# A change to a kernel

A Trainium2 kernel in Tile. Each change is traced through the code before it is run; then its result is given, and at the end why.

## The reference

~~~python
import jax, jax.numpy as jnp
from jax import lax
import numpy as np
D_MODEL = 1024
BATCH = 1
SEQ = 1024
DEPTH = 1
DEC_BATCH = 8
DEC_SEQ = 1
PAST_LEN = 8192
PAGE_SIZE = 128
D_A = D_MODEL
CHUNK = 128
N_GROUPS_A = D_A // CHUNK
GD_A = D_A // N_GROUPS_A
D_B = D_MODEL
POOL_WINDOWS = (2, 4, 8, 16)
N_GROUPS_B = len(POOL_WINDOWS)
GD_B = D_B // N_GROUPS_B
POOL_BUF = max(POOL_WINDOWS) - 1
PLE_DIM = 256
EPS = 1e-6
SPLITS = (D_A, 2 * D_A, 3 * D_A, 3 * D_A + D_B, 3 * D_A + 2 * D_B, 3 * D_A + 2 * D_B + D_MODEL)
D_IN = 3 * D_A + 2 * D_B + 2 * D_MODEL
kernel_name = "gated_chunk_gmlp_pool_hybrid_step"
def _rmsnorm(x, g):
    x32 = x.astype(jnp.float32)
    r = x32 * lax.rsqrt(jnp.mean(x32 * x32, axis=-1, keepdims=True) + EPS)
    return (r * g.astype(jnp.float32)).astype(x.dtype)
def _layernorm(x, g, b):
    x32 = x.astype(jnp.float32)
    mu = jnp.mean(x32, axis=-1, keepdims=True)
    xc = x32 - mu
    r = xc * lax.rsqrt(jnp.mean(xc * xc, axis=-1, keepdims=True) + EPS)
    return (r * g.astype(jnp.float32) + b.astype(jnp.float32)).astype(x.dtype)
def _chunk_spatial_mix(vn, w_s, b_s):
    bn, L, _ = vn.shape
    pad = (-L) % CHUNK
    vp = jnp.pad(vn, ((0, 0), (0, pad), (0, 0)))
    nc = (L + pad) // CHUNK
    vp = vp.reshape(bn, nc, CHUNK, N_GROUPS_A, GD_A)
    w = jnp.tril(w_s)
    s = jnp.einsum('hts,bcshd->bcthd', w, vp) + jnp.transpose(b_s)[None, None, :, :, None]
    return s.reshape(bn, nc * CHUNK, D_A)[:, :L]
def _pool_branch(xb, prev, pos0, w_lin, scale):
    bn, L, _ = xb.shape
    ext = jnp.concatenate([prev, xb], axis=1)
    e32 = ext.astype(jnp.float32)
    cs = jnp.concatenate([jnp.zeros_like(e32[:, :1]), jnp.cumsum(e32, axis=1)], axis=1)
    pos = pos0 + jnp.arange(L, dtype=jnp.int32)
    x32 = xb.astype(jnp.float32)
    outs = []
    for g, w in enumerate(POOL_WINDOWS):
        sl = slice(g * GD_B, (g + 1) * GD_B)
        win_sum = (cs[:, POOL_BUF + 1:POOL_BUF + 1 + L, sl]
                   - cs[:, POOL_BUF + 1 - w:POOL_BUF + 1 - w + L, sl])
        cnt = jnp.minimum(pos + 1, w).astype(jnp.float32)[None, :, None]
        outs.append(win_sum / cnt - x32[..., sl])
    pooled = jnp.stack(outs, axis=2).astype(xb.dtype)
    mixed = jnp.einsum('blgc,gcd->blgd', pooled, w_lin).reshape(bn, L, D_B) * scale
    return mixed, ext[:, -POOL_BUF:]
def _layer(h, p, prev_pool, pos0, pre_g, w_in, ln_g, ln_b, w_s, b_s, w_pool, pool_scale,
           w_pa, w_pb, w_out, post_g, w_ple, w_pg, ple_in_g, ple_out_g):
    L = h.shape[1]
    xn = _rmsnorm(h, pre_g)
    proj = jnp.einsum('bld,de->ble', xn, w_in)
    u, v, z_a, x_b, z_b, g_a, g_b = jnp.split(proj, SPLITS, axis=-1)
    u = jax.nn.gelu(u)
    vn = _layernorm(jax.nn.gelu(v), ln_g, ln_b)
    y_a = u * _chunk_spatial_mix(vn, w_s, b_s) * jax.nn.silu(z_a)
    pooled, new_pool = _pool_branch(x_b, prev_pool, pos0, w_pool, pool_scale)
    y_b = pooled * jax.nn.silu(z_b)
    m = (jax.nn.sigmoid(g_a) * jnp.einsum('ble,ed->bld', y_a, w_pa)
         + jax.nn.sigmoid(g_b) * jnp.einsum('ble,ed->bld', y_b, w_pb))
    h = h + _rmsnorm(jnp.einsum('bld,de->ble', m, w_out), post_g)
    e = jnp.einsum('blp,pd->bld', p, w_ple)
    gate = jax.nn.sigmoid(jnp.einsum('bld,de->ble', _rmsnorm(h, ple_in_g), w_pg))
    h = h + _rmsnorm(gate * e, ple_out_g)
    start = ((L - 1) // CHUNK) * CHUNK
    return h, vn[:, start:], new_pool
def setup_inputs(seed: int = 0) -> dict:
    key = jax.random.key(seed)
    ks = jax.random.split(key, 32)
    f32 = jnp.float32
    nrm = lambda k, shape, s: jax.random.normal(k, shape, f32) * s
    return {
        "x_prompt": nrm(ks[0], (BATCH, SEQ, D_MODEL), 1.0),
        "x_sample": nrm(ks[1], (DEC_BATCH, DEC_SEQ, D_MODEL), 1.0),
        "state_pool": nrm(ks[2], (DEPTH, DEC_BATCH, POOL_BUF, D_B), 1.0),
        "p_prompt": nrm(ks[3], (DEPTH, BATCH, SEQ, PLE_DIM), 1.0),
        "p_sample": nrm(ks[4], (DEPTH, DEC_BATCH, DEC_SEQ, PLE_DIM), 1.0),
        "pre_g": 1.0 + nrm(ks[5], (DEPTH, D_MODEL), 0.02),
        "w_in": nrm(ks[6], (DEPTH, D_MODEL, D_IN), D_MODEL ** -0.5),
        "ln_g": 1.0 + nrm(ks[7], (DEPTH, D_A), 0.02),
        "ln_b": nrm(ks[8], (DEPTH, D_A), 0.02),
        "w_s": nrm(ks[9], (DEPTH, N_GROUPS_A, CHUNK, CHUNK), CHUNK ** -0.5),
        "b_s": 1.0 + nrm(ks[10], (DEPTH, N_GROUPS_A, CHUNK), 0.02),
        "w_pool": nrm(ks[11], (DEPTH, N_GROUPS_B, GD_B, GD_B), GD_B ** -0.5),
        "pool_scale": 1.0 + nrm(ks[12], (DEPTH, D_B), 0.02),
        "w_pa": nrm(ks[13], (DEPTH, D_A, D_MODEL), D_A ** -0.5),
        "w_pb": nrm(ks[14], (DEPTH, D_B, D_MODEL), D_B ** -0.5),
        "w_out": nrm(ks[15], (DEPTH, D_MODEL, D_MODEL), D_MODEL ** -0.5),
        "post_g": 1.0 + nrm(ks[16], (DEPTH, D_MODEL), 0.02),
        "w_ple": nrm(ks[17], (DEPTH, PLE_DIM, D_MODEL), PLE_DIM ** -0.5),
        "w_pg": nrm(ks[18], (DEPTH, D_MODEL, D_MODEL), D_MODEL ** -0.5),
        "ple_in_g": 1.0 + nrm(ks[19], (DEPTH, D_MODEL), 0.02),
        "ple_out_g": 1.0 + nrm(ks[20], (DEPTH, D_MODEL), 0.02),
    }
def reference(x_prompt, x_sample, state_pool, p_prompt, p_sample, pre_g, w_in, ln_g, ln_b,
              w_s, b_s, w_pool, pool_scale, w_pa, w_pb, w_out, post_g, w_ple, w_pg,
              ple_in_g, ple_out_g):
    hp, hs = x_prompt, x_sample
    pv_list, pp_list, sv_list, sp_list = [], [], [], []
    for i in range(DEPTH):
        lw = (pre_g[i], w_in[i], ln_g[i], ln_b[i], w_s[i], b_s[i], w_pool[i], pool_scale[i],
              w_pa[i], w_pb[i], w_out[i], post_g[i], w_ple[i], w_pg[i], ple_in_g[i], ple_out_g[i])
        zero_prev = jnp.zeros((hp.shape[0], POOL_BUF, D_B), hp.dtype)
        hp, pv, pp = _layer(hp, p_prompt[i], zero_prev, 0, *lw)
        hs, sv, sp = _layer(hs, p_sample[i], state_pool[i], PAST_LEN, *lw)
        pv_list.append(pv); pp_list.append(pp); sv_list.append(sv); sp_list.append(sp)
    prompt_chunk_v = jnp.stack(pv_list)
    prompt_pool = jnp.stack(pp_list)
    sample_chunk_v = jnp.stack(sv_list)
    sample_pool = jnp.stack(sp_list)
    return (hp, hs, prompt_chunk_v, prompt_pool, sample_chunk_v, sample_pool)
_drawn_inputs = setup_inputs
def setup_inputs(seed=0):
    import zlib
    import numpy as np
    out = dict(_drawn_inputs(seed))
    spreads = {}
    factors = {'ln_g': 8.01,
     'ln_b': 8.462,
     'b_s': 33.898,
     'pool_scale': 23.579,
     'post_g': 13.128,
     'ple_in_g': 29.597,
     'ple_out_g': 19.795}
    for name, (base, spread) in spreads.items():
        noise = np.random.default_rng([zlib.crc32(name.encode()), seed]).standard_normal(out[name].shape)
        drawn = base * np.exp(spread * noise) if base else spread * noise
        out[name] = __import__('jax').numpy.asarray(drawn.astype(out[name].dtype))
    for name, factor in factors.items():
        out[name] = (out[name] * factor).astype(out[name].dtype)
    return out
~~~

## The kernel

This version passes the check below. Parts that the changes do not touch are left out, as marked.

~~~python
from contextlib import ExitStack
import concourse.bass as bass
import concourse.tile as tile
from concourse import mybir
from concourse._compat import with_exitstack
from concourse.masks import make_identity
F32 = mybir.dt.float32
F32R = mybir.dt.float32r
BF16 = mybir.dt.bfloat16
AF = mybir.ActivationFunctionType
ALU = mybir.AluOpType
P = 128
D = 1024
NB = D // P
SEQ = 1024
NS = 8
T = SEQ + NS
HALF = 512
QUART = 256
WIDE = T - HALF
QT = WIDE // 2
EPS = 1e-6
POOL_BUF = 15
FAST = (1, 1, 0, 1)
# ... lines 25 to 31 stand in the diff
SCRIPT = (('r', 0), ('n',), ('r', 1), ('p',), ('y',), ('r', 2), ('r', 3), ('x', 0), ('x', 1), ('b',), ('t',), ('r', 4), ('e', 2, 0), ('r', 5), ('e', 2, 1), ('e', 3, 0), ('m',), ('e', 3, 1), ('s',), ('r', 6))
MERGED = ((0, 'P1'), (1, 'P1'), (0, 'P2'), (1, 'P2'), (2, 'P1'), (2, 'P2'), (0, 'P7'), (0, 'P6'), (1, 'P7'), (1, 'P6'), (0, 'P5'), (0, 'P3'), (1, 'P5'), (1, 'P3'), (2, 'P7'), (2, 'P6'), (0, 'P4'), (1, 'P4'), (2, 'P5'), (2, 'P3'), (2, 'P4'))
LOADS = (('s',), ('w', 1), ('x', 4), ('x', 5), ('x', 6), ('x', 7), ('p',), ('q',))
HASTE = 8.0
# ... lines 36 to 41 left out
SLOTS = 46
AHEAD = 3
U0, V0, ZA0, XB0, ZB0, GA0, GB0 = (i * D for i in range(7))
class Op:
    def __init__(self, engine, seq, at, fixed):
        self.engine, self.seq, self.at, self.fixed = engine, seq, at, fixed
        self.calls, self.spent, self.busy, self.moved, self.table = [], [], 0.0, 0.0, 0
        self.before, self.after, self.names, self.fresh = set(), [], set(), set()
        self.late, self.ready, self.waits, self.patience = None, 0.0, 0, Planner.PATIENCE
        self.push = 0.0
class View:
    STEPS = ("rearrange", "bitcast", "unsqueeze", "to_broadcast")
    def __init__(self, name, model, steps=()):
        self.name, self.model, self.steps = name, model, steps
# ... lines 56 to 68 left out
        for step in self.steps:
# ... lines 70 to 72 left out
    def __init__(self, planner, engine):
        self.planner, self.engine = planner, engine
    def __getattr__(self, method):
        return lambda *args, **kwargs: self.planner.take(self.engine, method, args, kwargs)
class Planner:
    ENGINES = ("tensor", "vector", "scalar", "gpsimd", "sync")
# ... lines 79 to 82 left out
    def __init__(self, nc, slots, queues):
        self.nc, self.slots, self.queues = nc, slots, queues
        self.ops, self.seen, self.users, self.tags = [], {}, {}, {}
        self.makers, self.made, self.place = {}, {}, {}
        self.fixed, self.open, self.clock, self.patience = True, None, 0.0, self.PATIENCE
        self.push = 0.0
        for e in self.ENGINES:
            setattr(self, e, Taker(self, e))
# ... lines 91 to 93 left out
    def slot(self, name, model, make):
        self.tags[name], self.makers[name] = "slot", make
        return View(name, model)
# ... lines 97 to 110 left out
        row, parts = dims[0]
        first, start = divmod(start, row)
# ... lines 113 to 122 left out
    def run(ap):
        n = 1
        for s, m in reversed(list(ap.ap)[0 if bass.MemoryType.DRAM in str(ap.space) else 1 :]):
            if m == 1:
                continue
            if s != n:
                break
            n *= m
        return min(n * 4e-3, 4.0)
# ... lines 132 to 162 left out
            quick = quick and self.tags.get(reads[0].tensor.name) in (None, "slot")
# ... lines 164 to 200 left out
    def apart(self):
        self.open = None
    def wanted(self):
# ... lines 204 to 214 left out
        for op in self.ops:
            op.waits = len(op.before)
# ... lines 217 to 228 left out
        ready = {e: [] for e in self.ENGINES}
# ... lines 230 to 330 left out
):
    nc = tc.nc
    cpool = ctx.enter_context(tc.tile_pool(name="consts", bufs=1))
    spool = ctx.enter_context(tc.tile_pool(name="slots", bufs=1))
    small = ctx.enter_context(tc.tile_pool(name="small", bufs=20))
    dram = ctx.enter_context(tc.tile_pool(name="spill", bufs=1, space=bass.MemoryType.DRAM))
    accp = ctx.enter_context(tc.tile_pool(name="accp", bufs=1, space=bass.MemoryType.PSUM))
    bankp = ctx.enter_context(tc.tile_pool(name="bankp", bufs=2, space=bass.MemoryType.PSUM))
    plan = Planner(nc, SLOTS, {"bank": 2})
# ... lines 340 to 344 left out
    def slot(name, shape=(P, T), dt=F32):
        n_name[0] += 1
        name, n = f"{name}_{n_name[0]}", 1
        for d in shape[1:]:
            n *= d
        model = big.rearrange("p b t -> p (b t)")[:, :n].bitcast(dt)
        if len(shape) > 2:
            dims = "abc"[: len(shape) - 1]
            model = model.rearrange(f"p ({' '.join(dims)}) -> p {' '.join(dims)}", **dict(zip(dims, shape[1:])))
        return plan.slot(name, model, lambda i: spool.tile(list(shape), dt, tag=f"slot{i}", name=name, bufs=1))
    def sm(name):
        n_name[0] += 1
        return small.tile([P, 1], F32, tag="sm", name=f"{name}_{n_name[0]}")
    def banks(i):
        return one if i == 2 else [acc[i][:, q] for q in range(2)]
    def bank(name):
        n_name[0] += 1
        return plan.tile(bankp.tile([P, 512], F32, tag="bank", name=f"{name}_{n_name[0]}"), "bank")
    acc = [plan.tile(accp.tile([P, 2, 512], F32, tag=f"acc{i}", name=f"acc{i}"), "acc") for i in range(2)]
    one = [plan.tile(accp.tile([P, 512], F32, tag=f"one{i}", name=f"one{i}"), "acc") for i in range(2)]
    turns = {}
    def turn(key, things):
        turns[key] = turns.get(key, -1) + 1
        return things[turns[key] % len(things)]
    f32 = lambda ap: ap.bitcast(F32)
    def split(src, hi, lo):
        nc.scalar.activation(out=hi, in_=src, func=AF.Copy)
        nc.vector.tensor_tensor(out=lo, in0=src, in1=f32(hi), op=ALU.subtract)
    def dma(out, in_, by=None):
        (by or nc.sync).dma_start(out=out, in_=in_)
    def add(out, a, b):
        nc.vector.tensor_tensor(out=out, in0=a, in1=b, op=ALU.add)
    def sub(out, a, b):
        nc.vector.tensor_tensor(out=out, in0=a, in1=b, op=ALU.subtract)
# ... lines 379 to 386 left out
        nc.gpsimd.memset(rc[:, j : j + 1], 1.0 / (j + 1))
    none = cpool.tile([P, NS], F32, tag="none", name="none")
    nc.gpsimd.memset(none, 0.0)
    nc = plan
# ... lines 391 to 397 stand in the diff
            nc.vector.tensor_scalar(out=so_far[:n], in0=parts[-1][:n],
                                    scalar1=EPS if len(parts) == 1 else parts[0][:n], scalar2=None, op0=ALU.add)
            parts[:] = [so_far]
        parts.append(part)
    def rstd(parts, n=P, r=None):
        t, r = sm("ms"), sm("rstd") if r is None else r
        nc.vector.tensor_scalar(out=t[:n], in0=parts[-1][:n], scalar1=EPS if len(parts) == 1 else parts[0][:n],
                                scalar2=None, op0=ALU.add)
        nc.gpsimd.tensor_tensor(out=r[:n], in0=t[:n], in1=mhalf[:n], op=ALU.pow)
        return r
    def square_sum(src, n=P, bias=0.0, scratch=None):
# ... lines 409 to 416 left out
    def quarter(kp, j):
        both = big[:, 2 * kp : 2 * kp + 2, :].rearrange("p a t -> p (a t)")
        return (both[:, 2 * HALF :] if j else both[:, : 2 * HALF]).rearrange("p (k t) -> p k t", k=2)
    class Operand:
        QUARTERS = {"B11": (0, 0), "B12": (0, 1), "B21": (1, 0), "B22": (1, 1),
                    "T1": (0, 1), "T2": (0, 1), "T3": (0, 0), "T4": (1, 0)}
        def __init__(self, name, wide=WIDE):
            self.name, self.wide, self.parts = name, wide, {}
# ... lines 425 to 448 left out
        def at(self, what, k):
            return [part[:, k % 2, :] for part in self.parts[what, k // 2]]
    class Stored(Operand):
        ROWS = {"B11": ("b", 0, 0), "B21": ("b", 1, 0), "B22": ("b", 1, 1), "T2": ("low", 0, 0),
                "T1": ("low", 0, 1), "T4": ("high", 0, 0), "T3": ("high", 0, 1)}
        def __init__(self, name, b, low, high, wide=WIDE, free=None):
            super().__init__(name, wide)
            self.src, self.raw, self.free = {"b": b, "low": low, "high": high}, {}, free or {}
        def load(self, what):
            key, i, j = self.ROWS[what]
            first = self.wide if key == "low" else HALF
            c = slice(first, first + self.wide) if j else slice(0, first)
            for kk in range(2):
                r = (4 * i + 2 * kk) * P
                w = c.stop - c.start
                if what in self.free:
                    raw = self.free[what][:, kk * 2 * w : (kk + 1) * 2 * w].rearrange("p (k t) -> p k t", k=2)
                else:
                    raw = slot(f"{self.name}{what}", (P, 2, w))
                self.raw[what, kk] = raw
                dma(raw, self.src[key][r : r + 2 * P, c].rearrange("(k p) t -> p k t", p=P))
        def cut(self, what):
            for kk in range(2):
                split(self.raw.pop((what, kk)), *self.new(what, kk))
    def sums_of(lo, hi):
        a, b, c, d = lo[:, :HALF], lo[:, HALF:], hi[:, :HALF], hi[:, HALF:]
        sub(d, d, b)
        sub(b[:, :HALF], b[:, :HALF], a)
# ... lines 477 to 486 stand in the diff
            return self.raw[k][:, :, m * P : (m + 1) * P]
        def sums(self):
            if not self.kept:
                self.kept = [slot(f"{self.name}s", (P, 2, 4, P)) for _ in range(2)]
            return self.kept
        def prepare(self, what):
            w = slot(f"{self.name}w", (P, 2, 4, P), F32R)
            hi, lo = w[:, 0], w[:, 1]
            if what[0] == "A":
                split(self.quarter(int(what[1]) - 1, int(what[2]) - 1), hi, lo)
            elif what == "S2":
                s1, s4 = self.sums()
                add(s1[:, 0], self.quarter(1, 0), self.quarter(1, 1))
                sub(s1[:, 1], s1[:, 0], self.quarter(0, 0))
                sub(s4[:, 0], self.quarter(0, 1), s1[:, 1])
                split(s1[:, 1], hi, lo)
            elif what == "S3":
                s3 = self.sums()[1][:, 1]
                sub(s3, self.quarter(0, 0), self.quarter(1, 0))
                split(s3, hi, lo)
            else:
                split(self.sums()[0 if what == "S1" else 1][:, 0], hi, lo)
            self.ready[what] = hi, lo
    class Features:
        new = staticmethod(lambda wide: turn("wide", acc) if wide else turn("one", one))
        sums = (P, 2, WIDE)
        tail = True
        @staticmethod
        def view(ps, wide):
            return ps[:, :, :QT] if wide else ps
# ... lines 517 to 521 left out
        like = staticmethod(lambda t: t.rearrange("p (q t) -> p q t", q=2))
        cut = (slice(0, QT), slice(QT, HALF))
        bank = staticmethod(lambda ps, q: ps[:, q])
        @staticmethod
        def places():
            n = turn("pair", (0, 1))
            return one[n], one[1 - n], acc[0], acc[1]
    class Tokens:
        view = staticmethod(lambda ps, wide: ps)
        pieces = staticmethod(lambda ps, wide: [(ps, slice(0, HALF))])
        sums = (P, 2, HALF)
        tail = False
        like = staticmethod(lambda t: t)
        cut = (slice(0, HALF),)
        bank = staticmethod(lambda ps, q: ps)
        places = staticmethod(lambda: (acc[1][:, 0], one[1], one[0], acc[0][:, 0]))
# ... lines 538 to 541 left out
    class Turned(Weights):
        def __init__(self, pair, name):
            self.pair, self.name, self.ready, self.kept = pair, name, {}, None
        def fetch(self):
            pass
        def quarter(self, m, k):
            t = 2 * self.pair + m
            return big[:, 4 * k : 4 * k + 4, t * P : (t + 1) * P]
    def product(form, ps, weights, operand, what, first, last, again=False):
        plan.apart()
        wide = what not in ("B11", "B21", "T4")
        (wh, wl), early = weights, plan.clock < EARLY
        terms = [(k, i) for k in range(4) for i in range(3)]
        if early:
            terms = [(k, i) for kk in (0, 2) for ii in ((0, 1), (2,)) for k in (kk, kk + 1) for i in ii]
        for n, (k, i) in enumerate(terms):
            if early and n in (4, 6, 10):
                plan.apart()
            xh, xl = operand.at(what, k)
            w, x = ((wh, xh), (wl, xh), (wh, xl))[i] if early else ((wh, xh), (wh, xl), (wl, xh))[i]
            for o, c in form.pieces(ps, wide):
                nc.tensor.matmul(o, w[:, k, :], x[:, c], start=first and n == 0, stop=last and n == 11,
                                 skip_group_check=again)
    def halves(t, j):
        return Features.like(t[:, HALF:]) if j else t[:, :HALF]
    class Step:
        def __init__(self, prepare, run, evacuate, loads=None):
            self.prepare, self.run, self.evacuate, self.loads = prepare, run, evacuate, loads
            self.before, self.after, self.soonest = [], [], 0
    nothing = lambda: None
    def strassen(weights, operand, user, form=Features, order=None):
        steps, at = [], {}
        plan = (("P1", "A11", "B11", "r1"), ("P6", "S2", "T2", "r2"), ("P2", "A12", "B21", "r1"),
                ("P7", "S3", "T3", "r3"), ("P4", "A22", "T4", "r5"), ("P5", "S1", "T1", "r4"),
                ("P3", "S4", "B22", "r4"))
        place = {p: r for p, _, _, r in plan}
        def evacuate(p):
            ps = form.view(at[place[p]], p not in ("P1", "P2", "P4"))
            if p == "P1":
                both = slot("u", form.sums)
# ... lines 582 to 609 left out
            def run(p=p, a=a, b=b, r=r):
                new = r not in at
                if new:
                    at[r] = form.new(r not in ("r1", "r5"))
                product(form, at[r], weights.ready[a], operand, b, new, True, not new)
            steps.append(Step(lambda a=a: weights.prepare(a), run, lambda p=p: evacuate(p)))
        steps[0].loads = lambda: (weights.fetch(), user.loads())
        steps[-1].after.append(user.finish)
        return steps
    def seeded(weights, operand, user, form=Features, last=False):
        steps, at, cut, like = [], {}, form.cut, form.like
        plan_of = (("P1", "A11", "B11"), ("P7", "S3", "T3"), ("P6", "S2", "T2"), ("P2", "A12", "B21"),
                   ("P5", "S1", "T1"), ("P4", "A22", "T4"), ("P3", "S4", "B22"))
        part = lambda ps, q, c: form.bank(ps, q)[:, : c.stop - c.start]
# ... lines 624 to 645 left out
        for p, a, b in plan_of:
            def run(p=p, a=a, b=b):
                if p == "P1":
                    at.update(zip(("r1", "r4", "r2", "r3"), form.places()))
                r = {"P1": "r1", "P2": "r1", "P4": "r4", "P7": "r3"}.get(p, "r2")
                new = p in ("P1", "P7")
                if last and p == "P3":
                    for c in (slice(0, QUART), slice(QUART, HALF)):
                        product(columns(c), at[r], weights.ready[a], operand, b, False, True, True)
                        user.direct(0, 1, at[r][:, c], slice(HALF + c.start, HALF + c.stop))
# ... lines 656 to 665 stand in the diff
            self.pair, self.key, self.out = pair, key, None
            self.todo = []
        def loads(self):
            pass
        def outs(self):
            if self.out is None:
                self.out = [slot(self.key) for _ in range(2)]
            return self.out
        def direct(self, m, j, ps):
            nc.scalar.activation(out=halves(self.outs()[m], j), in_=ps, func=self.func)
        def summed(self, m, j, ps, u, free=None):
            add(halves(self.outs()[m], j), ps, u)
            self.todo.append((m, j))
        def spans(self):
            todo, self.todo = self.todo, []
            for m in range(2):
# ... lines 682 to 691 stand in the diff
    def run_stream(steps, first):
        for s in range(first, len(steps)):
            step = steps[s]
            for f in step.before:
                f()
            if s + FETCH < len(steps):
                for t in range(fetched[0], s + FETCH + 1):
                    if steps[t].loads:
                        steps[t].loads()
                fetched[0] = max(fetched[0], s + FETCH + 1)
            for t in range(prepared[0], min(len(steps), s + AHEAD + 1)):
                if steps[t].soonest > s:
                    break
                steps[t].prepare()
                prepared[0] = t + 1
            step.run()
            step.evacuate()
            for f in step.after:
                f()
    FETCH = 6
    fetched, prepared = [0], [0]
    class Moving:
        def __init__(self, src, nk, name):
            self.src, self.nk, self.name = src, nk, name
            self.raw, self.hi, self.lo = {}, {}, {}
        def fetch(self, n, by=None):
            for kk in range(self.nk // 2):
                r = self.raw[n, kk] = slot(f"{self.name}raw", (P, 2, HALF))
                dma(r, self.src[kk * 2 * P : (kk + 1) * 2 * P, n * HALF : (n + 1) * HALF]
                    .rearrange("(k p) m -> p k m", p=P), by)
        def cut(self, n, kks=None):
# ... lines 723 to 730 left out
        def at(self, n, k):
            return self.hi[n, k // 2][:, k % 2, :], self.lo[n, k // 2][:, k % 2, :]
# ... lines 733 to 753 left out
    def sample_turned(src, nk, gain=None):
        st = slot("sst", (P, nk, NS))
        ps = bank("psst").rearrange("p (k t) -> p k t", t=16)
# ... lines 757 to 765 left out
        rows, ps = {}, []
        def load(r):
            for k in (r, r + 1):
                t = rows[k] = slot(f"{key}row", (P, D))
                dma(t, src[k * P : (k + 1) * P, :])
        def run(r):
            if not ps:
                ps.append(bank("sps"))
            sample_round(ps[0], turned(), lambda k, j: rows[k][:, j * HALF : (j + 1) * HALF], r)
            if r == NB - 2:
                finish(ps[0])
# ... lines 777 to 813 left out
        ps = bank("pxe").rearrange("p (k t) -> p k t", k=NB)
# ... lines 815 to 819 left out
    def pushed(key, do, *args):
        plan.push = PUSH[key]
        do(*args)
        plan.push = 0.0
    S = NB
    xop = Operand("x")
    inp = lambda c0, i: w_in[:, c0 + 2 * i * P : c0 + (2 * i + 2) * P]
    NPAIR = NB // 2
# ... lines 828 to 832 left out
        ps = bank("vt")
# ... lines 834 to 858 left out
        nm, part = sm("nmean"), sm("npart")
# ... lines 860 to 901 left out
        ps = bank("lncol")
# ... lines 903 to 936 left out
    def sample_spatial():
        ps = bank("smix").rearrange("p (h t) -> p h t", h=NB)
# ... lines 939 to 941 left out
        first = lnt["bs"].rearrange("p (h t) -> p h t", h=NB)[:, :, :1]
        add(smix_s, smix_s, first.to_broadcast([P, NB, NS]))
    kept = {}
    for key in ("ga", "gb", "ya", "yb"):
        kept[key] = dram.tile([D, T], F32, tag=key, name=key)
    for key, w in (("ya", WIDE), ("yb", WIDE), ("wo", HALF), ("wg", HALF)):
        kept[key + "low"] = dram.tile([HALF, 2 * w], F32, tag=key + "low", name=key + "low")
        kept[key + "high"] = dram.tile([HALF, HALF + w], F32, tag=key + "high", name=key + "high")
    kept["h"] = dram.tile([T, D], F32, tag="h", name="h")
    kept["mix"] = dram.tile([D, SEQ], F32, tag="mix", name="mix")
    kept["e"] = dram.tile([T, D], F32, tag="e", name="e")
    hscales, scales = cpool.tile([P, NB], F32, tag="hscales", name="hscales"), {}
# ... lines 954 to 961 stand in the diff
        sums_of(lo, hi)
        if w == HALF:
            spill(key + "low", b, lo)
        else:
            r = kept[key + "low"][b * P : (b + 1) * P, :]
# ... lines 967 to 970 left out
    def stored(key, src, width, free=None):
# ... lines 972 to 978 left out
    class U(User):
        func = AF.Gelu_apprx_tanh
        def done(self):
            us[self.pair] = self.out
    class ZA(User):
        func = AF.Silu
        def done(self):
            u = us.pop(self.pair)
# ... lines 987 to 993 stand in the diff
                                               in1=lnt["off"][:, b].unsqueeze(1).to_broadcast([P, NB, P]),
                                               op0=ALU.mult, op1=ALU.add)
                mul(zt, zt, mixed)
                mul(z[:, SEQ:], z[:, SEQ:], smix_s[:, b, :])
        def store(self):
# ... lines 999 to 1005 stand in the diff
    masks = {}
    def pool_state():
        dma(state_sb[: NS * POOL_BUF], state.rearrange("b r d -> (b r) d"))
    def small_tables():
        for g, w in enumerate(WINDOWS):
            m = masks[g] = small.tile([P, NS], F32, tag="mask", name=f"mask{g}", bufs=NPAIR)
            nc.gpsimd.memset(m, 1.0)
            nc.gpsimd.affine_select(out=m, in_=m, pattern=[[-POOL_BUF, NS]], compare_op=ALU.is_ge,
# ... lines 1014 to 1020 stand in the diff
        ps = bank("state").rearrange("p (b t) -> p b t", b=NB)
        for b in range(NB):
            nc.tensor.matmul(ps[:, b, :NS], state_sb[:n, b * P : (b + 1) * P], masks[b // 2][:n, :],
                             start=True, stop=True)
        nc.vector.tensor_copy(past, ps[:, :, :NS])
    class XB(User):
        def tails(self):
            ps = bank("tail")
            b = 2 * self.pair
# ... lines 1030 to 1061 left out
    def mixes(g):
        steps, held = [], {}
        def loads():
            held["raw"] = slot("wpool", (P, 2, 2 * P))
            dma(held["raw"], w_pool[g].rearrange("(k p) m -> p k m", p=P))
        def prepare():
            w = slot("wpoolw", (P, 2, 2, 2 * P), F32R)
            split(held["raw"], w[:, 0], w[:, 1])
            held["w"] = w
        for m in range(2):
# ... lines 1072 to 1083 left out
            def evacuate(m=m):
                z = zbs[g][m]
                for j in range(2):
                    nc.vector.scalar_tensor_tensor(out=halves(z, j), in0=Features.view(held[m, j], j == 1),
                                                   scalar=col(1, 2 * g + m), in1=halves(z, j),
                                                   op0=ALU.mult, op1=ALU.mult)
            steps.append(Step(nothing if m else prepare, run, evacuate))
        steps[0].loads = loads
        return steps
    class Merge(User):
        def loads(self):
            self.out = [reload(self.key, 2 * self.pair + m, self.key) for m in range(2)]
        def row(self, m, j):
            return halves(big[:, 2 * self.pair + m, :], j)
        def direct(self, m, j, ps):
            mul(self.row(m, j), ps, halves(self.out[m], j))
        def summed(self, m, j, ps, u, free=None):
            free = ps if free is None else free
            add(free, ps, u)
            self.direct(m, j, free)
    class MergeB(Merge):
        def direct(self, m, j, ps):
# ... lines 1106 to 1113 stand in the diff
    vsteps, vusers = [], []
    for i, (w, u) in enumerate(pairs_of(V0, V, "v")):
# ... lines 1116 to 1131 stand in the diff
    merged = lambda src, i: src[:, 2 * i * P : (2 * i + 2) * P]
    pausers = [Merge(i, "ga") for i in range(NPAIR)]
    pasteps = [seeded(Weights(merged(w_pa, i), "pa"), yaop, u)
               for i, u in enumerate(pausers)]
    pbusers = [MergeB(i, "gb") for i in range(NPAIR)]
    pbsteps = [seeded(Weights(merged(w_pb, i), "pb"), ybop, u)
               for i, u in enumerate(pbusers)]
    every = lambda groups: [s for g in groups for p in g for s in p]
    steps = [vsteps[i][EDGE.index(p)] for i, p in MERGED]
    steps += [s for p in vsteps[EDGES:] + gasteps for s in p] + every(usteps)
    late = []
    for g, (x, z, mix) in enumerate(bsteps):
        steps += x[:LATE] + late + x[LATE:] + z
# ... lines 1145 to 1152 stand in the diff
    flow = [s for p in gasteps for s in p] + [s for p in usteps[0] for s in p]
    for n, t in enumerate([NB - 1, *range(NB - 1)]):
        s = 5 + 4 * n
        at(flow[s - 2], lambda t=t: v_fetch(t))
        at(flow[s], lambda t=t: ln_stats(t))
        at(flow[s], lambda t=t: ln_apply(t))
        at(flow[s + 1], lambda t=t: v_split(t))
        at(flow[s + 5], lambda t=t: spatial(t))
    at(flow[4], lambda: ln_stats(S, NS))
    at(flow[5], lambda: ln_apply(S, NS))
    at(flow[6], sample_spatial)
# ... lines 1164 to 1170 stand in the diff
        at(bsteps[g][1][4], u.tails)
        for i in range(2):
            at(bsteps[g][1][1 + 2 * i], lambda u=u, i=i: u.window(i))
        def store(g=g):
            for m in range(2):
                spill("yb", 2 * g + m, zbs[g][m])
            if g >= 2:
                yblow[g] = [reload("yb", 2 * (g - 2) + m, "yblow") for m in range(2)]
        at(bsteps[g][2][1], store)
        if g >= 2:
            then = bsteps[g + 1][1] if g + 1 < NPAIR else gbsteps[1]
# ... lines 1182 to 1187 left out
    def turn_over(op, loads, cuts, parts=PARTS):
        for what, l, c in zip(parts, loads, cuts):
# ... lines 1190 to 1218 left out
    half = lambda j: slice(j * HALF, (j + 1) * HALF)
    h_of, parts, hn_of, samples = {}, {}, {}, {}
# ... lines 1221 to 1223 left out
        def loads(self):
            pass
# ... lines 1226 to 1230 left out
        def direct(self, m, j, ps):
            t = self.tile(m)
            gather(parts[t], square_sum(ps))
            nc.scalar.activation(out=h_of[t][:, half(j)], in_=ps, func=AF.Copy)
        def summed(self, m, j, ps, u, free=None):
            t = self.tile(m)
            o = h_of[t][:, half(j)]
            add(o, ps, u)
            gather(parts[t], square_sum(o))
        def finish(self):
            pass
# ... lines 1242 to 1258 left out
        parts[t] = []
# ... lines 1260 to 1266 left out
        b, src = slot("hblocks", (P, D)), kept["h"][t * P : (t + 1) * P, :]
# ... lines 1268 to 1273 left out
        plan.patience = HASTE
        for t in ts:
            do(t)
        plan.patience = plan.PATIENCE
# ... lines 1278 to 1315 left out
        def direct(self, m, j, ps, c=None):
            gated(2 * self.pair + m, c or half(j), ps)
            if m:
                gate_finish(2 * self.pair + m)
        def summed(self, m, j, ps, u, free=None):
            t = 2 * self.pair + m
            o = ge[t][:, half(j)]
            add(o, ps, u)
            gated(t, half(j), o)
        def finish(self):
            for m in range(2):
                if 2 * self.pair + m in ge:
                    gate_finish(2 * self.pair + m)
# ... lines 1329 to 1340 left out
    for step in outsteps[0][2:]:
        step.soonest = whole
# ... lines 1343 to 1363 left out
    we = Moving(w_ple, 2, "we")
# ... lines 1365 to 1370 left out
        src = p_prompt[h * HALF : (h + 1) * HALF].rearrange("(p t) c -> p t c", t=4)
# ... lines 1372 to 1384 left out
        raw = we.raw[n, 0]
# ... lines 1386 to 1388 left out
        we.hi[n, 0], we.lo[n, 0] = hi, lo
# ... lines 1390 to 1393 left out
        ps = banks(e_ps[q, n])
# ... lines 1395 to 1405 left out
        ps = e_ps.pop((q, n))
# ... lines 1407 to 1415 left out
        e, ps, turned = slot("es", (P, D)), bank("sps"), sample_turned(praw[2], 2)
# ... lines 1417 to 1422 left out
        raw = we.raw[0, 0] = slot("weraw", (P, 2, HALF))
# ... lines 1424 to 1437 left out
        get = {"s": lambda: dma(xe[:NS], x_sample), "x": x_load, "p": lambda: p_load(1),
               "q": lambda: dma(psl[:NS], p_sample), "w": lambda s: steps[s].loads()}
# ... lines 1440 to 1446 left out
        fetched[0] = HEAD + AHEAD
        early_loads()
        plan.fixed = False
        ps = bank("warm")
# ... lines 1451 to 1521 left out
def kernel(**inputs):
# ... lines 1523 to 1529 left out
    for name in _INS:
        a = _np.ascontiguousarray(inputs[name])
        arrays[f"in_{name}_dram"] = a
        args.append(nc.dram_tensor(f"in_{name}_dram", a.shape, _mybir.dt.from_np(a.dtype), kind="ExternalInput").ap())
    for i, (shape, dtype) in enumerate(_OUTS):
        dt = _mybir.dt.from_np(_np.dtype(dtype))
        args.append(nc.dram_tensor(f"out_{i}_dram", shape, dt, kind="ExternalOutput").ap())
# ... lines 1537 to 1540 left out
~~~

## The check

Each version is built for the chip and then run in the instruction-level simulator with its race detector on. The run must end, and the outputs must be finite and agree with the reference within bounds. A version can fail by a data race, a semaphore race, a deadlock, NaN or inf, wrong values, a read of memory that it has not written, or a refusal by the build. The simulator fills memory that was never written with NaN and refuses most reads of bytes that still belong to an earlier tile. Tile gives a tile its slot at its first write; tiles of one tag take their slots in the order in which the code first writes them, while other ready work may be reordered; a deadlock over slots is found when the kernel is built.

## Change 1, to the kernel above

~~~diff
--- before.py
+++ after.py
@@ -25,7 +25,7 @@
 SIDES = (0, 1, 0, 0, 0, 1, 0, 0)
 EARLY = 40.0
 WE = 1
-PUSH = {'hs': -4.0, 'norm': -5.0, 'half': 0.0, 'cut': -1.0, 'e': 2.0, 'we': -2.0, 'vw': -9.0, 'p': 3.0, 'out': 1.0}
+PUSH = {'hs': -4.0, 'norm': -5.0, 'half': 0.0, 'cut': -1.0, 'e': 2.0, 'we': -2.0, 'vw': -9.0, 'p': 3.0, 'out': 3.0, 'tok': 1.0}
 WARM = 9
 EDGES = 3
 HEAD = 7
@@ -391,7 +391,10 @@
     junk = cpool.tile([P, HALF], BF16, tag="junk", name="junk")
     big = cpool.tile([P, NB, T], F32, tag="big", name="big")
     flat = big.rearrange("p b t -> p (b t)")
-    KEPT = 8 * WIDE
+    KEPT = 4 * D
+    def room(i):
+        first = i * D if i < 4 else KEPT + (i - 4) * D
+        return flat[:, first : first + D]
     def gather(parts, part, n=P):
         if parts:
             so_far = sm("sofar")
@@ -477,10 +480,12 @@
         add(a, d[:, :HALF], a)
         sub(c, c, a)
     class Weights:
-        def __init__(self, src, name):
-            self.src, self.name, self.ready, self.kept = src, name, {}, None
+        def __init__(self, src, name, rooms=None, kept=None):
+            self.src, self.name, self.ready, self.rooms = src, name, {}, rooms
+            self.kept = kept and [room(i).rearrange("p (a k m) -> p a k m", a=2, m=P) for i in kept]
         def fetch(self):
-            self.raw = [slot(f"{self.name}raw", (P, 4, 2 * P)) for _ in range(2)]
+            self.raw = [room(i).rearrange("p (k m) -> p k m", k=4) for i in self.rooms] if self.rooms else [
+                slot(f"{self.name}raw", (P, 4, 2 * P)) for _ in range(2)]
             for i, r in enumerate(self.raw):
                 dma(r, self.src[i * HALF : (i + 1) * HALF].rearrange("(k p) m -> p k m", p=P))
         def quarter(self, m, k):
@@ -656,10 +661,128 @@
                     return
                 product(Tokens if r in ("r1", "r4") else form, at[r], weights.ready[a], operand, b,
                         new, True, not new)
-            steps.append(Step(lambda a=a: weights.prepare(a), run, lambda p=p: pushed("out", evacuate, p)))
+            steps.append(Step(lambda a=a: weights.prepare(a), run, lambda p=p: pushed("out" if form.tail else "tok", evacuate, p)))
         steps[0].loads = lambda: (weights.fetch(), user.loads())
         steps[-1].after.append(user.finish)
         return steps
+    class Second:
+        PLACES = {"B11": (0, 0), "B12": (0, 1), "B21": (1, 0), "B22": (1, 1),
+                  "T1": (0, 1), "T2": (1, 1), "T3": (0, 0), "T4": (1, 0)}
+        def __init__(self, operand, what):
+            self.operand, self.what, self.parts = operand, what, {}
+            i, j = operand.QUARTERS[what]
+            self.raw = [quarter(2 * i + kk, j)[:, :, :HALF] for kk in range(2)]
+        def prepare(self, kk=None):
+            if kk is None:
+                (b11, b12), (b21, b22) = ([r[:, :, :QUART], r[:, :, QUART:]] for r in self.raw)
+                sub(b12, b12, b11)
+                sub(b22, b22, b12)
+                sub(b11, b22, b11)
+                sub(b21, b21, b22)
+                return
+            self.parts[kk] = [slot(f"second{c}", (P, 2, HALF), F32R) for c in "hl"]
+            split(self.raw[kk], *self.parts[kk])
+        def at(self, what, k):
+            kk, j = self.PLACES[what]
+            parts = self.parts[kk] if what[0] == "T" else self.operand.parts[self.what, kk]
+            return [p[:, k, j * QUART : (j + 1) * QUART] for p in parts]
+    def duet(a, b, second):
+        sides, ats, banked, w = (a, b), ({}, {}), {}, {}
+        plan_of = (("P1", "A11", "B11", "r1"), ("P7", "S3", "T3", "r3"), ("P6", "S2", "T2", "r2"),
+                   ("P2", "A12", "B21", "r1"), ("P5", "S1", "T1", "r2"), ("P3", "S4", "B22", "r2"))
+        like, view, cuts = Features.like, lambda ps: Features.view(ps, True), Features.cut
+        def evacuate(n, p):
+            at, user = ats[n], sides[n][1]
+            one, two = at["r1"], at["r2"]
+            if p == "P1":
+                for q, c in enumerate(cuts):
+                    nc.scalar.activation(out=two[:, q, : c.stop - c.start], in_=one[:, c], func=AF.Copy)
+                nc.scalar.activation(out=two[:, 1, HALF - QT : QT], in_=none, func=AF.Copy)
+            elif p == "P7":
+                at["w"] = slot("w", (P, WIDE))
+                nc.scalar.activation(out=like(at["w"]), in_=view(at["r3"]), func=AF.Copy)
+            elif p == "P6":
+                if not n:
+                    banked["t"] = flat[:, KEPT + 3 * D + 2 * NS : KEPT + 4 * D + 2 * NS].rearrange("p (n t) -> p n t", n=2)
+                for q, c in enumerate(cuts):
+                    add(banked["t"][:, n, c], two[:, q, : c.stop - c.start], at["w"][:, c])
+            elif p == "P2":
+                user.direct(0, 0, one)
+            elif p == "P5":
+                user.summed(1, 1, view(two), like(at["w"]), like(at["w"]))
+            else:
+                user.direct(0, 1, view(two))
+        def main(n):
+            for p, key, what, r in plan_of:
+                def run(n=n, p=p, key=key, what=what, r=r):
+                    if p == "P1":
+                        ats[n].update(zip(("r1", "r4", "r2", "r3"), Features.places()))
+                    new = p in ("P1", "P7")
+                    product(Tokens if r == "r1" else Features, ats[n][r], sides[n][0].ready[key],
+                            second.operand, what, new, True, not new)
+                yield Step(lambda n=n, key=key: sides[n][0].prepare(key), run,
+                           lambda n=n, p=p: pushed("out", evacuate, n, p))
+        def weights():
+            first, then = (side[0].quarter(1, 1) for side in sides)
+            (x11, x12), (x21, x22) = ([x[:, 2 * k : 2 * k + 2] for k in range(2)] for x in (first, then))
+            def part(name, src, keys):
+                n = src.shape[1]
+                t = slot(name, (P, 2, n, P), F32R)
+                split(src, t[:, 0], t[:, 1])
+                for i, key in enumerate(keys):
+                    w[key] = [t[:, c, 2 * i : 2 * i + 2] for c in range(2)]
+            part("qx", first, ("A11", "A12"))
+            part("qy", x22, ("A22",))
+            add(x22, x21, x22)
+            sub(x21, x11, x21)
+            sub(x11, x22, x11)
+            sub(x12, x12, x11)
+            part("qs", then, ("S3", "S1"))
+            part("qs", first, ("S2", "S4"))
+        small = {"P1": ("A11", "B11", 2), "P7": ("S3", "T3", 3), "P6": ("S2", "T2", 2), "P2": ("A12", "B21", 1),
+                 "P5": ("S1", "T1", 2), "P4": ("A22", "T4", 3), "P3": ("S4", "B22", 2)}
+        def sub_run(p):
+            key, what, r = small[p]
+            new = p in ("P1", "P7")
+            if new:
+                banked[r] = bank("q")[:, :QUART]
+                banked[1] = ats[0]["r1"][:, :QUART]
+            plan.apart()
+            wh, wl = w[key]
+            terms = [(k, a, x) for k in range(2) for xh, xl in [second.at(what, k)]
+                     for a, x in ((wh, xh), (wh, xl), (wl, xh))]
+            for n, (k, a, x) in enumerate(terms):
+                nc.tensor.matmul(banked[r], a[:, k], x, start=new and n == 0, stop=n == 5, skip_group_check=not new)
+        def sub_out(p):
+            t = lambda n, j: banked["t"][:, n, j * QUART : (j + 1) * QUART]
+            ps = banked[small[p][2]]
+            if p == "P1":
+                nc.scalar.activation(out=banked[1], in_=ps, func=AF.Copy)
+            elif p == "P7":
+                add(t(1, 1), ps, t(1, 1))
+            elif p == "P6":
+                add(t(1, 0), ps, t(1, 0))
+            elif p == "P2":
+                a[1].part(1, 0, 0, ps, t(0, 0))
+            elif p == "P5":
+                b[1].part(1, 0, 1, ps, t(1, 1))
+            elif p == "P4":
+                b[1].part(1, 0, 0, ps, t(1, 0))
+            else:
+                a[1].part(1, 0, 1, ps, t(0, 1))
+        def group(ps, prepare=nothing):
+            def run():
+                for p in ps:
+                    sub_run(p)
+                    pushed("out", sub_out, p)
+            return Step(prepare, run, nothing)
+        x, y = list(main(0)), list(main(1))
+        x[0].loads = lambda: (a[0].fetch(), a[1].loads())
+        y[0].loads = lambda: (b[0].fetch(), b[1].loads())
+        ends = group(("P5", "P4")), group(("P3",))
+        ends[1].after += [b[1].shape, a[1].finish, b[1].finish]
+        return ([*x[:5], y[0], x[5]],
+                [*y[1:5], group(("P1", "P7"), weights), y[5], group(("P6", "P2"))], ends)
     class User:
         func = AF.Copy
         def __init__(self, pair, key="o"):
@@ -682,10 +805,17 @@
                 js = sorted(j for mm, j in todo if mm == m)
                 if js:
                     yield self.out[m], slice(HALF if js[0] else 0, T if js[-1] else HALF), m
-        def finish(self):
+        def part(self, m, j, n, ps, u):
+            c = slice(j * HALF + n * QUART, j * HALF + (n + 1) * QUART)
+            add(self.outs()[m][:, c], ps, u)
+            if (m, j) not in self.todo:
+                self.todo.append((m, j))
+        def shape(self):
             if self.func != AF.Copy:
                 for t, c, _ in self.spans():
                     nc.scalar.activation(out=t[:, c], in_=t[:, c], func=self.func)
+        def finish(self):
+            self.shape()
             self.done()
         def done(self):
             pass
@@ -954,8 +1084,8 @@
     kept["wg"] = dram.tile([D, D], F32, tag="wg", name="wg")
     def spill(key, b, src, by=None):
         (by or nc.sync).dma_start(out=kept[key][b * P : (b + 1) * P, :], in_=src)
-    def reload(key, b, name):
-        t = slot(name)
+    def reload(key, b, name=None, there=None):
+        t = slot(name) if there is None else there
         dma(t, kept[key][b * P : (b + 1) * P, :])
         return t
     def store_sums(key, b, lo, hi, w=WIDE):
@@ -987,7 +1117,7 @@
             for m, z in enumerate(self.out):
                 b = 2 * self.pair + m
                 mul(z, z, u[m])
-                mixed = slot("mixed", (P, SEQ))
+                mixed = flat[:, KEPT + 2 * T : KEPT + 2 * T + SEQ]
                 dma(mixed, kept["mix"][b * P : (b + 1) * P, :])
                 zt, mixed = (a.rearrange("p (t c) -> p t c", c=P) for a in (z[:, :SEQ], mixed))
                 nc.vector.scalar_tensor_tensor(out=mixed, in0=mixed, scalar=lncol[:, 0, b : b + 1],
@@ -999,7 +1129,8 @@
             for m, z in enumerate(self.out):
                 spill("ya", 2 * self.pair + m, z)
             if self.pair >= 2:
-                self.others = [reload("ya", 2 * (self.pair - 2) + m, "yalow") for m in range(2)]
+                self.others = [reload("ya", 2 * (self.pair - 2) + m, there=flat[:, KEPT + m * T : KEPT + (m + 1) * T])
+                               for m in range(2)]
         def sums(self, m):
             store_sums("ya", 2 * (self.pair - 2) + m, self.others[m], self.out[m])
     q_h, q_l, zbs, yblow = {}, {}, {}, {}
@@ -1014,7 +1145,7 @@
                                     fill=0.0, base=w - 1 - POOL_BUF, channel_multiplier=1)
             nc.gpsimd.affine_select(out=m, in_=m, pattern=[[POOL_BUF, NS]], compare_op=ALU.is_ge,
                                     fill=0.0, base=POOL_BUF - 1, channel_multiplier=-1)
-    state_sb, tail = flat[:, KEPT : KEPT + D], flat[:, KEPT + 2 * T : KEPT + 2 * T + D]
+    state_sb = tail = flat[:, KEPT + 2 * T : KEPT + 2 * T + D]
     past = cpool.tile([P, NB, NS], F32, tag="past", name="past")
     def state_sums():
         n = NS * POOL_BUF
@@ -1106,8 +1237,9 @@
             o, row = halves(self.out[m], j), self.row(m, j)
             mul(o, ps, o)
             add(row, row, o)
-    def pairs_of(c0, cls, key):
-        return [(Weights(inp(c0, i), key), cls(i, key)) for i in range(NPAIR)]
+    def pairs_of(c0, cls, key, kept=()):
+        return [(Weights(inp(c0, i), key, c0 != V0 and turn("rooms", ((0, 1), (2, 3))), (4, 5) if i in kept else None),
+                 cls(i, key)) for i in range(NPAIR)]
     def at(step, f):
         step.after.append(f)
     EDGE = ("P1", "P2", "P7", "P6", "P5", "P3", "P4")
@@ -1116,16 +1248,23 @@
         vsteps.append(strassen(w, xop, u, order=EDGE) if i < EDGES else seeded(w, xop, u))
         vusers.append(u)
     gasteps = [seeded(w, xop, u) for w, u in pairs_of(GA0, Gate, "ga")]
+    second, ends = Second(xop, "T4"), {}
+    def duo(a, b):
+        *lists, then = duet(a, b, second)
+        ends[id(lists[1][-1])] = then
+        return lists
     usteps = []
     zausers = []
-    for (w, u), (wz, z) in zip(pairs_of(U0, U, "u"), pairs_of(ZA0, ZA, "za")):
-        usteps.append((seeded(w, xop, u), seeded(wz, xop, z)))
-        zausers.append(z)
+    for n, (u, z) in enumerate(zip(pairs_of(U0, U, "u", ()), pairs_of(ZA0, ZA, "za", ()))):
+        usteps.append(duo(u, z) if n in (0, 1, 2, 3) else [seeded(*side) for side in ((u[0], xop, u[1]), (z[0], xop, z[1]))])
+        zausers.append(z[1])
     bsteps, xusers = [], []
     for g, ((w, u), (wz, z)) in enumerate(zip(pairs_of(XB0, XB, "xb"), pairs_of(ZB0, ZB, "zb"))):
         bsteps.append((seeded(w, xop, u), seeded(wz, xop, z), mixes(g)))
         xusers.append(u)
-    gbsteps = [seeded(w, xop, u) for w, u in pairs_of(GB0, Gate, "gb")]
+    gb = pairs_of(GB0, Gate, "gb", (2, 3))
+    gbsteps = [seeded(w, xop, u) for w, u in gb]
+    gbsteps[1:3] = duo(*gb[1:3])
     c = [T + 4 * w for w in (0, HALF, HALF + WIDE, HALF + 2 * WIDE)]
     through = {what: flat[:, c[i] : c[i + 1]] for i, what in enumerate(("T4", "T1", "B22"))}
     yaop, ybop = stored("ya", kept["ya"], WIDE, through), stored("yb", kept["yb"], WIDE)
@@ -1145,8 +1284,14 @@
         late = mix
     steps += gbsteps[0][:LATE] + late + gbsteps[0][LATE:]
     steps += [s for p in gbsteps[1:] + pasteps + pbsteps for s in p]
+    for i in range(len(steps) - 1, -1, -1):
+        for n, step in enumerate(ends.get(id(steps[i]), ())):
+            steps.insert(i + 2 + 2 * n, step)
     at(vsteps[0][0], ln_loads)
     at(vsteps[1][4], spatial_weights)
+    at(vsteps[3][0], second.prepare)
+    for kk in range(2):
+        at(vsteps[3][2 + 2 * kk], lambda kk=kk: second.prepare(kk))
     for i, u in enumerate(vusers):
         at(steps[steps.index(vsteps[i][-1]) + 3], lambda u=u, i=i: v_sample(u.out, i))
     at(vsteps[3][0], ln_rows)
@@ -1164,7 +1309,7 @@
     at(flow[8], spatial_offsets)
     uflow = every(usteps) + bsteps[0][0] + bsteps[0][1]
     for i, z in enumerate(zausers):
-        at(uflow[14 * (i + 1) + 1], z.store)
+        at(uflow[14 * (i + 1) + 2], z.store)
     at(bsteps[0][0][2], pool_state)
     at(bsteps[0][0][4], state_sums)
     for g, u in enumerate(xusers):
~~~

### Trace

1. The hunks in order.
- `PUSH`: 'out' goes to 3.0 and 'tok' is new. These are scheduling weights only.
- `KEPT` goes from 8·520 = 4160 to 4096. `room(i)` names `flat[:, i*1024 : (i+1)*1024]` inside `big`.
- `Weights` may place `raw` in rooms and `kept` in rooms 4 and 5.
- `seeded` picks its push key by `form.tail`.
- New classes and functions: `Second`, `duet`, `User.part` and `User.shape`. They touch `acc`, `one`, tag "bank", slots and `flat`.
- `reload` can write into a given region.
- `mixed` and `others` move into `flat`; `state_sb` and `tail`, already views of `flat`, now share one region.
- `pairs_of` hands out rooms (0,1) and (2,3) in turn. U/ZA pairs and gb[1:3] use `duo`, and the `ends` steps are inserted later.
- `second.prepare` is hung on `vsteps[3]`, and `z.store` moves one step later.

2. Layout of `flat`, which holds 8·1032 = 8256 floats. `quarter(kp, j)` starts at kp·2064, plus 1024 when j is 1.
- T4 is (1,0), so `Second.raw` is `quarter(2,0)` = [4128,5152) and `quarter(3,0)` = [6192,7216).
- Rooms 0–3 are [0,4096), room 4 is [4096,5120) and room 5 is [5120,6144).
- `others` is [4096,6160), and `mixed`, `state_sb` and `tail` are [6160,7184).
- `banked["t"]` starts at 4096+3072+16 = 7184 and ends at 8208, which is at most 8256.

All ranges are in bounds, and `t` starts exactly where `mixed` ends. The old `KEPT` left 8·WIDE at the front free, and rooms 0–3 take only 4096 of it.

3. Do rooms overwrite live x data?
- V pairs get `c0 != V0` False, so they keep slots.
- Rooms are first filled for `gasteps[0]`. With `FETCH = 6` that load is traced six steps early, at the second step of `vsteps[3]`.
- T2 and T3 lie in rooms 0–3, apart from the last 32 floats of `quarter(1, 1)`, and `MERGED` runs P7 and P6 for pairs 0–2 before that point, so those operand parts already exist as slots.
- The lines that build the parts (425–448) are left out.
- `Second.raw` lies above 4096 and is untouched by these loads.

4. Does a room get refilled before its last reader is traced? Each pair has seven steps. The load for pair n+2 is traced at step 7(n+2)−6 = 7n+8, and pair n's prepares are traced `AHEAD = 3` early, so they finish by step 7n+3.
- `turn` is called per group in build order: ga 0–3, u 0–3, za 0–3. So u_n and za_n both take index n mod 2.
- `pairs_of(U0…)` runs fully before `pairs_of(ZA0…)`. The counter is 0–3 for ga, 4–7 for u and 8–11 for za.
- u_n and za_n therefore get the same rooms, and they are the two sides a and b of one `duet`. Likewise xb_g (12+g) and zb_g (16+g) share rooms.

5. Follow duet 0. The order is x0..x4, y0, x5, y1..y4, group(weights), y5, group, at local positions 0–13.
- `x[0].loads` is traced at local step −6 and fills rooms (0,1) with the U weights.
- `y[0].loads` belongs to position 5. The loop `for t in range(fetched[0], s + FETCH + 1)` reaches it at s = −1 and fills rooms (0,1) with the ZA weights.
- At s = −1, prepares reach `s + AHEAD` = 2, so x0 (A11), x1 (S3) and x2 (S2) are prepared by the end of that trip.
- Within one trip the loads come before the prepares. At s = −1 the ZA DMA is traced first, and then x2's prepare.
- So "S2" of side a reads `self.quarter(1, 0)` and the other quarters after they hold ZA weights. A12 (x3) and the `quarter(1, 1)` used in `weights()` do the same.

6. Is the shared-room reading in step 4 right?
- `turn` does `turns[key] = turns.get(key, -1) + 1` and returns `things[turns[key] % 2]`.
- Both list comprehensions are arguments of `zip`, so each is evaluated completely, and each consumes four turns.
- `c0 != V0 and turn(...)` short-circuits only for V.
- Four is even, so the parity restarts for each group: u0→(0,1), u1→(2,3), u2→(0,1), u3→(2,3), and za0→(0,1), za1→(2,3) and so on.

The reading stands. `Weights.fetch` uses `self.rooms` whenever it is truthy, and a tuple such as (0,1) is truthy.

7. Could the planner's reordering undo this? The rooms are plain views of `big`, one tile written long before.
- `Planner.take` (within lines 164–200) is left out. It records calls in trace order, and its `Op.before` sets hold dependencies.
- A dependency drawn from trace order puts the ZA DMA before the x2 prepare as write then read. This is ordered, and it carries the wrong matrix.
- The bytes are written and finite, and they belong to the same tile, so neither NaN nor a stale-tile refusal follows.

8. Arithmetic consequence in duet n.
- In `weights()`, `first` and `then` are `quarter(1, 1)` of each side, and both name the same bytes. So x11 = x21 and x12 = x22.
- `add(x22, x21, x22)` is followed by `sub(x21, x11, x21)`, which zeroes x11 and x21.
- The second-level products for `u` and `z_a` are therefore wrong regardless of fetch timing, and `y_a` is wrong with them.
- For xb_g and zb_g, zb's load sits at local 7 and is traced at s = 1, before the xb prepares of S1's successors at positions 5 and 6 ("A22" reads `quarter(1, 1)`). That also yields zb's weights in `x_b`.
- gb1 and gb2 take turns 21 and 22, so they get different rooms and that duet is free of this fault.

9. Legality of the new operands.
- In-place `sub` with `in0 == in1 == out` runs on VectorE from SBUF at the same partitions.
- Each `add` that reads PSUM has one PSUM input: `two[...]` with `at["w"]` in a slot, or `ps` with `t` in `flat`.
- The new matmuls write 256 columns, which is within one bank.
- The ScalarE seed of `banked[1]` is fp32. It lands where a's P1 and P2 matmuls wrote, so the written bits are set unless a later first matmul cleared them.
- `places()` alternates `one[n]`, so b's r1 is the other bank. The next duet's P1 on a's bank comes after group(P6,P2). The seed is added onto as intended.

10. Slots and banks.
- `Second` holds four slots for a long time, and the rooms remove raw, `mixed` and `others` slots in exchange. The peak against `SLOTS = 46` cannot be formed, because the planner's lines are left out.
- Each duet takes two "bank" tiles of 2. They are released by `ends` at positions 15 and 17.
- `flow` places `v_fetch`, `spatial` and similar steps during `usteps[0]`, up to flow[38]. The two q banks are first taken at local 11, which is flow[39], so they do not overlap.
- `state_sums` sits at `bsteps[0][0][4]`, after P3's end step. `tails` is later still. No cycle shows in the printed lines.

11. Remaining region sharing.
- gb2 and gb3 both keep sums in rooms 4 and 5. gb2's last use (S4, y5 at position 12) is prepared before gb3's S3 (position 15 or later), so that overlap is closed by trace order.
- `mixed` is reused for m = 0 and 1 in sequence, with write, read and write traced in order.

12. Weighing. The shared rooms of u_n and za_n, and of xb_g and zb_g, follow from the printed `turn` and `pairs_of` on every schedule. They give finite but wrong projections. A slot deadlock or a build refusal is possible only through unseen planner lines and ranks below. The forecast is a run that ends with outputs far from the reference.

Verdict before the run: it gives wrong values (chance of passing: 4 in 100).

### Result

The version gave wrong values.

~~~text
output 0 (1, 1024, 1024): relative error 1.043e+00 (under 2e-2 is asked for); farthest at (0, 670, 328): 116.18617248535156 for -36.29178237915039
output 1 (8, 1, 1024): relative error 1.020e+00 (under 2e-2 is asked for); farthest at (7, 0, 975): -121.99380493164062 for 3.050321102142334
output 2 (1, 1, 128, 1024): relative error 8.124e-07 (under 2e-2 is asked for); farthest at (0, 0, 23, 187): 53.427730560302734 for 53.42760467529297
output 3 (1, 1, 15, 1024): relative error 6.223e-07 (under 2e-2 is asked for); farthest at (0, 0, 4, 695): 3.1139674186706543 for 3.11397123336792
output 4 (1, 8, 1, 1024): relative error 7.679e-07 (under 2e-2 is asked for); farthest at (0, 7, 0, 333): 24.26169776916504 for 24.26165199279785
output 5 (1, 8, 15, 1024): relative error 1.474e-07 (under 2e-2 is asked for); farthest at (0, 2, 14, 861): -2.5207414627075195 for -2.5207386016845703
~~~

## Trying a fix

Outputs 0 and 1 miss by 1.043e+00 and 1.020e+00; outputs 2 to 5 agree. Steps 4 to 8 find the shared rooms of `u` and `z_a`. For `xb` and `zb`, which stay `seeded`, sharing also needs curing.
Two more slips stand in `duet`. `weights` is prepared with position 11, at s = 8; the next pair's load (position 14, `FETCH` 6) is traced first in that same trip, so alternating rooms alone still lose `quarter(1, 1)`. And `Features.places` gives both sides `acc[0]` as r2, while `y[0]` stands before `x[5]`: its P1 evacuation overwrites the sum that a's P3 must extend.
This repair supplies distinct rooms inside each pair, reads the quarters one step earlier, and runs `x[5]` before `y[0]`. Preparing `weights` with `y[4]` covers a following duet and a following `seeded` alike.

~~~diff
--- before.py
+++ after.py
@@ -780,8 +780,9 @@
         x[0].loads = lambda: (a[0].fetch(), a[1].loads())
         y[0].loads = lambda: (b[0].fetch(), b[1].loads())
+        y[4].prepare = lambda: (b[0].prepare("S1"), weights())
         ends = group(("P5", "P4")), group(("P3",))
         ends[1].after += [b[1].shape, a[1].finish, b[1].finish]
-        return ([*x[:5], y[0], x[5]],
-                [*y[1:5], group(("P1", "P7"), weights), y[5], group(("P6", "P2"))], ends)
+        return ([*x, y[0]],
+                [*y[1:5], group(("P1", "P7")), y[5], group(("P6", "P2"))], ends)
     class User:
         func = AF.Copy
@@ -1239,5 +1240,6 @@
             add(row, row, o)
     def pairs_of(c0, cls, key, kept=()):
-        return [(Weights(inp(c0, i), key, c0 != V0 and turn("rooms", ((0, 1), (2, 3))), (4, 5) if i in kept else None),
+        rooms = lambda i: ((0, 1), (2, 3))[i % 2 if c0 in (GA0, GB0) else int(c0 in (ZA0, ZB0))]
+        return [(Weights(inp(c0, i), key, c0 != V0 and rooms(i), (4, 5) if i in kept else None),
                  cls(i, key)) for i in range(NPAIR)]
     def at(step, f):
~~~

U and XB keep rooms 0 and 1, ZA and ZB rooms 2 and 3, and the gates alternate. `weights` is now traced at s = 7, after S2 and A12 of side b and before the load at s = 8. a's P3 is evacuated before b seeds `acc[0]`. The new slots of `weights` are asked for one step earlier, so slot pressure may rise. The left-out reloads into `through` could still meet gb3's rooms; that is the main remaining risk. Chance of passing: 68 in 100.

The patched version passed the check.

The run confirms that the three repairs, printed in two hunks, are enough together, and the feared clash with `through` does not show. None was run alone, and the patched version was not run on a chip. The patch cures the faults and keeps rooms, `Second` and both duet levels. It gives up the placing of side b's P1 before side a's P3, and holds the slots of `weights` one step longer.

## Why change 1 failed

Two kinds of dataflow fault follow from the code. The message does not separate them, and neither was run alone.

**Rooms.** A fixed buffer may be refilled only after its last reader has been traced. Before the change each `fetch` took new slots by `slot(f"{self.name}raw", ...)`, so no later load could reach an earlier holder's matrix. The rooms took that protection away, both within a pair and towards the next load.

**Partial sum.** A PSUM place that holds an open sum may not be seeded for another one. `seeded` uses the same `places()`, but its pairs run one after the other. `duet` interleaves them, and side a's P1+P6+P5 for block (0, 1) was lost.

V keeps its slots, so outputs 2 and 4 hold.

The rule comes from the code: trace order decides which data a view holds. The faults lie in the order in which the code writes and reads, not in a rule of the chip.

The trace in hindsight. The forecast was right. Steps 4–6 decided it, but the `acc[0]` overwrite was missed: step 9 checked only "r1".

Step 8 errs in two places:
- "that duet is free of this fault" holds only for rooms shared inside the pair; gb1's matrix is still lost. gb3 takes turn 23, gb1's rooms. Its load (position 14) is traced at s = 8, before `weights()` (position 11) in the same trip. The patched version prepares `weights` at s = 7.
- "zb's load sits at local 7": two inserted steps make it 9 for g = 0, traced at s = 3. There "A22" (position 7) is still hit. For g ≥ 1 this depends on `LATE`, which is left out.

Correct outputs 3 and 5 do not refute the xb fault, since A22·T4 likely feeds only the first 512 tokens.

Steps 3, 7 and 10 rested on left-out lines. The completed runs settle slots and banks for the versions run.

To carry over. When fixed buffers are handed out in rotation while objects are built, compare each prefetch's trace position with the last read by the previous holder. When two product sequences are interleaved, list every PSUM place that both take and check that no seed lands on a sum that is still open.
